# A change to a kernel

A Trainium2 kernel in raw Bass. Each change is traced through the code before it is run; then its result is given, and at the end why.

## The inputs

From the reference program:

~~~python
D_MODEL = 1024
BATCH = 1
SEQ = 512
DEPTH = 2
DEC_BATCH = 8
DEC_SEQ = 8
PAST_LEN = 4096
PAGE_SIZE = 128
N_MIXERS = 2
N_A_LAYERS = (DEPTH + 1) // 2
N_B_LAYERS = DEPTH // 2
HEAD_SIZE = 64
RWKV_HEADS = D_MODEL // HEAD_SIZE
DECAY_LORA = 64
AAA_LORA = 64
GATE_LORA = 128
GN_EPS = 6.4e-4
CONV_WIDTH = 31
LN_EPS = 1e-5
N_KEYS = 128
N_EXPERTS = N_KEYS * N_KEYS
PEER_HEADS = 8
PEER_TOPK = 16
PEER_DQ = 256
PEER_DK_HALF = PEER_DQ // 2
PEER_BLOCK = 128
RMS_EPS = 1e-6
kernel_name = "rwkv7_conformerconv_peer_hybrid_step"
_drawn_inputs = setup_inputs
def setup_inputs(seed: int = 0) -> dict:
    key = jax.random.key(seed)
    ks = iter(jax.random.split(key, 64))
    f32 = jnp.float32
    nrm = lambda shape, scale: jax.random.normal(next(ks), shape, f32) * scale
    D, A, Bn = D_MODEL, N_A_LAYERS, N_B_LAYERS
    H, N = RWKV_HEADS, HEAD_SIZE
    return {
        "x_prompt": nrm((BATCH, SEQ, D), 1.0),
        "x_sample": nrm((DEC_BATCH, DEC_SEQ, D), 1.0),
        "state_wkv": nrm((A, DEC_BATCH, H, N, N), 0.5),
        "state_shift": nrm((A, DEC_BATCH, D), 1.0),
        "state_conv": nrm((Bn, DEC_BATCH, CONV_WIDTH - 1, D), 0.5),
        "rwkv_mu": jax.random.uniform(next(ks), (A, 6, D), f32),
        "rwkv_w_rkv": nrm((A, 3, D, D), D ** -0.5),
        "rwkv_w0": nrm((A, D), 0.5) - 1.0,
        "rwkv_w1": nrm((A, D, DECAY_LORA), D ** -0.5),
        "rwkv_w2": nrm((A, DECAY_LORA, D), 0.5 * DECAY_LORA ** -0.5),
        "rwkv_a0": nrm((A, D), 0.1),
        "rwkv_a1": nrm((A, D, AAA_LORA), D ** -0.5),
        "rwkv_a2": nrm((A, AAA_LORA, D), 0.5 * AAA_LORA ** -0.5),
        "rwkv_g1": nrm((A, D, GATE_LORA), D ** -0.5),
        "rwkv_g2": nrm((A, GATE_LORA, D), GATE_LORA ** -0.5),
        "rwkv_k_k": 0.85 + nrm((A, D), 0.05),
        "rwkv_k_a": 1.0 + nrm((A, D), 0.05),
        "rwkv_r_k": nrm((A, H, N), 0.1),
        "rwkv_ln_w": 1.0 + nrm((A, D), 0.05),
        "rwkv_ln_b": nrm((A, D), 0.01),
        "rwkv_w_o": nrm((A, D, D), D ** -0.5),
        "conv_w_pw1": nrm((Bn, D, 2 * D), D ** -0.5),
        "conv_b_pw1": nrm((Bn, 2 * D), 0.01),
        "conv_w_dw": nrm((Bn, CONV_WIDTH, D), CONV_WIDTH ** -0.5),
        "conv_b_dw": nrm((Bn, D), 0.01),
        "conv_ln_g": 1.0 + nrm((Bn, D), 0.05),
        "conv_ln_b": nrm((Bn, D), 0.01),
        "conv_w_pw2": nrm((Bn, D, D), D ** -0.5),
        "conv_b_pw2": nrm((Bn, D), 0.01),
        "norm_mix": 1.0 + nrm((DEPTH, D), 0.05),
        "norm_ffn": 1.0 + nrm((DEPTH, D), 0.05),
        "peer_w_q": nrm((DEPTH, D, PEER_HEADS * PEER_DQ), D ** -0.5),
        "peer_sub_keys": nrm((DEPTH, PEER_HEADS, 2, N_KEYS, PEER_DK_HALF), PEER_DK_HALF ** -0.5),
        "peer_u": nrm((DEPTH, N_EXPERTS, D), D ** -0.5),
        "peer_v": nrm((DEPTH, N_EXPERTS, D), PEER_HEADS ** -0.5),
        "norm_final": 1.0 + nrm((D,), 0.05),
    }
def setup_inputs(seed=0):
    import zlib
    import numpy as np
    out = dict(_drawn_inputs(seed))
    spreads = {}
    factors = {'rwkv_ln_b': 2.774,
     'conv_b_pw1': 4.516,
     'conv_b_dw': 3.308,
     'conv_ln_b': 4.989,
     'conv_b_pw2': 3.636}
    for name, (base, spread) in spreads.items():
        noise = np.random.default_rng([zlib.crc32(name.encode()), seed]).standard_normal(out[name].shape)
        drawn = base * np.exp(spread * noise) if base else spread * noise
        out[name] = __import__('jax').numpy.asarray(drawn.astype(out[name].dtype))
    for name, factor in factors.items():
        out[name] = (out[name] * factor).astype(out[name].dtype)
    return out
~~~

## The kernel

This version passes the check below. Parts that the changes do not touch are left out, as marked.

~~~python
import concourse.bass as bass
from concourse import mybir
from contextlib import ExitStack
import numpy as np
F32 = mybir.dt.float32
U32 = mybir.dt.uint32
ALU = mybir.AluOpType
ACT = mybir.ActivationFunctionType
AX = mybir.AxisListType
P = 128
D = 1024
C = D // P
T = 512
SB, ST = 8, 8
NS = SB * ST
N = T + NS
HALF = N // 2
NB = T // P
# ... lines 19 to 21 left out
HEADS, TOPK, NKEYS = 8, 16, 128
# ... lines 23 to 30 left out
NPAR = TAP0 + TAPS
class Steps:
    def __init__(self, sem, names, start=0, a_pass_ahead=False):
        self.sem, self.names, self.next = sem, list(names), 0
        self.start = len(self.names) if a_pass_ahead else start
    def value(self, name, i=0):
        return i * len(self.names) + (self.start + self.names.index(name) + 1)
    def all_before(self, i):
        return i * len(self.names) + self.start
    def before(self, name, i):
        assert self.start == len(self.names)
        return i * len(self.names) + (self.names.index(name) + 1)
    def begin(self, engine):
        assert self.start and self.next == 0
        engine.sem_inc(self.sem, self.start)
    def at(self, name):
        assert self.names[self.next] == name, (name, self.names[self.next])
        self.next = (self.next + 1) % len(self.names)
        return self.sem
class Region:
    def __init__(self, tensor, at=0):
        self.tensor, self.at = tensor, at
    def cut(self, *shape, parts=P, dtype=F32):
        n = int(np.prod(shape))
        view = self.tensor[0:parts, self.at:self.at + n]
        self.at += n
        assert self.at <= self.tensor.shape[1], (self.at, self.tensor.shape)
        if dtype != F32:
            view = view.bitcast(dtype)
        if len(shape) == 2:
            view = view.rearrange("p (a b) -> p a b", b=shape[1])
        if len(shape) == 3:
            view = view.rearrange("p (a b c) -> p a b c", b=shape[1], c=shape[2])
        return view
def halves(view):
    return view.rearrange("p (a b) -> p a b", b=HALF)
def of_banks(psum, bank, parts=slice(0, P)):
    return psum[parts, bank:bank + 2, 0:HALF]
def unsq(view, axis, n):
    return view.unsqueeze(axis).to_broadcast(list(view.shape[:axis]) + [n] + list(view.shape[axis:]))
def rmsnorm(nc, K, gain, out, store=None, ahead=()):
    n = K.name()
    act_s = Steps(K.sem(f"{n}_act"), [f"square{c}" for c in range(C)] + ["root"])
    pe_s = Steps(K.sem(f"{n}_pe"), [f"summed{c}" for c in range(C)])
    dve_s = Steps(K.sem(f"{n}_dve"), [f"scaled{c}" for c in range(C)])
# ... lines 76 to 78 left out
    with nc.Block() as block:
        @block.scalar
        def _(act):
            for c in range(C):
                if c >= 2:
                    act.wait_ge(pe_s.sem, pe_s.value(f"summed{c - 2}"))
                act.activation(sq[c % 2], K.x[:, c, :], ACT.Square).then_inc(act_s.at(f"square{c}"), 1)
            act.wait_ge(pe_s.sem, pe_s.value(f"summed{C - 1}"))
            act.activation(halves(root), of_banks(K.ps, 0), ACT.Sqrt,
                                      bias=K.eps[:, 0:1], scale=1.0 / D).then_inc(act_s.at("root"), 1)
        @block.tensor
        def _(pe):
            for c in range(C):
                pe.wait_ge(act_s.sem, act_s.value(f"square{c}"))
                for h in range(2):
                    last = pe.matmul(K.ps[:, h, 0:HALF], K.ones, sq[c % 2][:, h * HALF:(h + 1) * HALF],
                                     start=c == 0, stop=c == C - 1)
                last.then_inc(pe_s.at(f"summed{c}"), 1)
        @block.vector
        def _(dve):
            dve.wait_ge(act_s.sem, act_s.value("root"))
            dve.reciprocal(inv, root)
            dve.drain()
            for c in range(C):
                dve.scalar_tensor_tensor(out=out[:, c, :], in0=K.x[:, c, :],
                                                    scalar=K.par[:, gain, c:c + 1], in1=inv,
                                                    op0=ALU.mult, op1=ALU.mult).then_inc(dve_s.at(f"scaled{c}"), 1)
        @block.sync
        def _(sp):
            for buffer, source, loaded in ahead:
                sp.dma_start(buffer, source).then_inc(loaded, 16)
            if store is not None:
                for c in range(C):
# ... lines 112 to 153 stand in the diff
        @block.sync
        def _(sp):
            pairs = [(K.x, I["x"]), (K.par, I["par"]), (K.cst, I["cst"]), (K.level, I["level"])]
            for dst, src in pairs:
                sp.dma_start(dst, src).then_inc(loaded, 16)
            sp.wait_ge(loaded, 16 * len(pairs))
        @block.gpsimd
        def _(pool):
            for j, eps in enumerate((RMS_EPS, GN_EPS, LN_EPS)):
                pool.memset(K.eps[:, j:j + 1], eps)
def time_mix_inputs(nc, K, I, h, xx, xm, hid_wa, hid_g, loaded):
# ... lines 165 to 169 left out
    dve_s = Steps(K.sem(f"{n}_dve"), mixes)
    pe_s = Steps(K.sem(f"{n}_pe"), [f"used{m}_{k}" for m in (3, 4, 5) for k in range(C)])
    tmp = [K.small[:, 0:N], K.small[:, N:2 * N]]
    with nc.Block() as block:
        @block.sync
        def _(sp):
            sp.wait_ge(rows_ready, 1)
            sp.dma_start(I["o_shift"], new_shift).then_inc(stored, 16)
            sp.wait_ge(stored, 16)
        @block.vector
        def _(dve):
            dve.wait_ge(loaded, 32)
            hs, xs = (v[:, :, T:N].rearrange("p c (b t) -> p c b t", t=ST) for v in (h, xx))
            dve.tensor_tensor(xx[:, :, 1:T], h[:, :, 0:T - 1], h[:, :, 1:T], ALU.subtract)
            dve.tensor_scalar(xx[:, :, 0:1], h[:, :, 0:1], -1.0, None, ALU.mult)
            dve.tensor_tensor(xs[:, :, :, 0], shift, hs[:, :, :, 0], ALU.subtract)
            for c in range(C):
                dve.tensor_tensor(xs[:, c, :, 1:ST], hs[:, c, :, 0:ST - 1], hs[:, c, :, 1:ST], ALU.subtract)
            dve.drain()
            q = 0
            for m in (3, 4, 5):
                for k in range(C):
                    if q >= 2:
                        dve.wait_ge(pe_s.sem, q - 1)
                    dve.scalar_tensor_tensor(out=tmp[q % 2], in0=xx[:, k, :],
                                                        scalar=K.par[:, MU0 + m, k:k + 1], in1=h[:, k, :],
                                                        op0=ALU.mult, op1=ALU.add).then_inc(dve_s.at(f"mixed{m}_{k}"), 1)
                    dve.scalar_tensor_tensor(out=xm[m - 3][:, k, :], in0=xx[:, k, :],
                                             scalar=K.par[:, MU0 + m - 3, k:k + 1], in1=h[:, k, :],
                                             op0=ALU.mult, op1=ALU.add)
                    q += 1
        @block.tensor
        def _(pe):
            pe.wait_ge(loaded, 32)
            q = 0
            for m, part, lo, hi in ((3, slice(0, 64), 0, 64), (4, slice(64, P), 64, 128), (5, slice(0, P), 128, 256)):
                for k in range(C):
                    pe.wait_ge(dve_s.sem, dve_s.value(f"mixed{m}_{k}"))
                    for s in range(2):
                        last = pe.matmul(K.ps[part, 2 * (m - 3) + s, 0:HALF], low[:, k, lo:hi],
                                         tmp[q % 2][:, s * HALF:(s + 1) * HALF],
                                         start=k == 0, stop=k == C - 1)
                    last.then_inc(pe_s.at(f"used{m}_{k}"), 1)
                    q += 1
        @block.scalar
        def _(act):
            act.activation(new_shift[:, :, 0:1], h[:, :, T - 1:T], ACT.Copy)
            act.activation(new_shift[:, :, 1:], h[:, :, T:N].rearrange("p c (b t) -> p c b t", t=ST)[:, :, :, ST - 1],
                           ACT.Copy)
            act.drain().then_inc(rows_ready, 1)
            act.wait_ge(pe_s.sem, pe_s.value(f"used3_{C - 1}"))
            act.activation(halves(hid_wa[0:64, :]), of_banks(K.ps, 0, slice(0, 64)), ACT.Tanh)
            act.wait_ge(pe_s.sem, pe_s.value(f"used4_{C - 1}"))
            act.activation(halves(hid_wa[64:P, :]), of_banks(K.ps, 2, slice(64, P)), ACT.Copy)
            act.wait_ge(pe_s.sem, pe_s.value(f"used5_{C - 1}"))
            act.activation(halves(hid_g), of_banks(K.ps, 4), ACT.Sigmoid)
def wkv(nc, K, I, xm, y_out, hid_wa, hid_g, R, wo_loaded):
# ... lines 227 to 230 left out
    av, v_s, g_s, nrm = f(), f(), f(), f()
# ... lines 232 to 234 left out
    at, rt, bt, kt = (factors[:, j, :] for j in range(4))
    s_at_rt = R.cut(2, NS)
    ba, rk = lprev, sq
    y_s, yc, ysq, sd = e_pos, e_neg, e_prev, nrm
# ... lines 239 to 274 left out
    pe_s = Steps(K.sem("wkv_pe"),
                 ["w", "k", "a", "r", "norm", "v", "g", "bonus", "tok_v", "tok_b", "tok_k"]
                 + [f"gram_{x}{e}" for e in range(2) for x in ("L", "LT", "G", "RB", "RK")]
                 + [f"{x}{l}_{e}" for l in range(1, LEVELS) for x in ("y", "turn", "dXT") for e in range(2)]
                 + ["R0", "s_tok", "s_gram0", "s_gram1", "U0", "Y0", "S0"]
                 + ["s_y1", "R1", "s_d1", "U1", "Y1", "S1"]
# ... lines 281 to 288 left out
    dve_s = Steps(K.sem("wkv_dve"),
                  ["logs", "rk", "factors", "bonus"]
                  + [f"{x}{e}" for e in range(2) for x in ("maskLT", "level0_", "gramG", "gramRB", "gramRK")]
                  + [f"XT{l}_{e}" for l in range(1, LEVELS) for e in range(2)]
                  + ["s_gram", "state0", "s_X1", "state1", "s_X2", "state2", "s_RT", "state3"]
                  + ["s_y", "s_exp", "yc", "s_state", "y"], a_pass_ahead=True)
    pool_s = Steps(K.sem("wkv_pool"), ["s_at_rt"] + [f"co{l}_{e}" for l in range(1, LEVELS) for e in range(2)])
    assert NB == 4 and SLEVELS == 3
    ps = K.ps
# ... lines 298 to 302 left out
    with nc.Block() as block:
# ... lines 304 to 374 left out
                pe.wait_ge(act_s.sem, act_s.value("norm", i))
# ... lines 376 to 513 left out
                pe.wait_ge(act_s.sem, act_s.value("Y", i))
# ... lines 515 to 538 left out
                act.wait_ge(pe_s.sem, pe_s.value("norm", i))
# ... lines 540 to 588 left out
                act.wait_ge(dve_s.sem, dve_s.value("yc", i))
# ... lines 590 to 593 left out
        def _(dve):
            dve_s.begin(dve)
            tt, ts, stt = dve.tensor_tensor, dve.tensor_scalar, dve.scalar_tensor_tensor
            dve.memset(s_state, 0.0).then_inc(zeroed, 1)
            with dve.Fori(0, C) as i:
# ... lines 599 to 617 left out
                dve.wait_ge(act_s.sem, act_s.value("norm", i))
# ... lines 619 to 623 left out
                stt(out=rk, in0=r_s, scalar=prm[:, R_K:R_K + 1], in1=kf, op0=ALU.mult, op1=ALU.mult).then_inc(dve_s.at("rk"), 1)
# ... lines 625 to 631 left out
                tt(bt, ba, e_neg, ALU.mult).then_inc(dve_s.at("factors"), 1)
# ... lines 633 to 635 left out
                tt(halves(bon), of_banks(ps, 6), halves(v_s), ALU.mult).then_inc(dve_s.at("bonus"), 1)
# ... lines 637 to 639 left out
                for e in range(2):
                    dve.wait_ge(pe_s.sem, pe_s.value(f"gram_LT{e}", i))
                    tt(XT[:, e], gram(e, "LT"), unsq(lev(0, 1), 1, NB), ALU.mult).then_inc(dve_s.at(f"maskLT{e}"), 1)
                    dve.drain()
                    tt(XT[:, e], XT[:, e], unsq(K.ident, 1, NB), ALU.add).then_inc(dve_s.at(f"level0_{e}"), 1)
                    for name, dst, mask in (("G", G, K.m_before), ("RB", RB, K.m_upto), ("RK", RK, K.m_upto)):
                        dve.wait_ge(pe_s.sem, pe_s.value(f"gram_{name}{e}", i))
                        tt(dst[:, e], gram(e, name), unsq(mask, 1, NB), ALU.mult).then_inc(dve_s.at(f"gram{name}{e}"), 1)
                dve.wait_ge(stored, i * 64 + 64)
                dve.memset(state, 0.0)
                for l in range(1, LEVELS):
                    for e in range(2):
                        dve.wait_ge(pe_s.sem, pe_s.value(f"dXT{l}_{e}", i))
                        rows = later(XT[:, e].rearrange("p b f -> p (b f)"), l)
                        tt(rows, rows, packed(ps[:, 4 * e + 2, 0:T // 2], l), ALU.add).then_inc(dve_s.at(f"XT{l}_{e}"), 1)
# ... lines 655 to 677 left out
                tt(scoT, sLT, unsq(lev(1, 1)[0:NS, 0:NS], 1, 2), ALU.mult).then_inc(dve_s.at("s_gram"), 1)
# ... lines 679 to 682 left out
                tt(sco, sL, unsq(lev(2, 0)[0:NS, 0:NS], 1, 2), ALU.mult).then_inc(dve_s.at("s_X1"), 1)
                update_state(1)
                dve.wait_ge(pe_s.sem, pe_s.value("s_d2", i))
                tt(sXT, sXT, ps[0:NS, 4, 0:2 * NS].rearrange("p (e f) -> p e f", f=NS), ALU.add).then_inc(dve_s.at("s_X2"), 1)
# ... lines 687 to 694 left out
                tt(sr_tok, s_rows[0:NS, :], ps[0:NS, 4, 0:P], ALU.add).then_inc(dve_s.at("s_RT"), 1)
# ... lines 696 to 698 left out
                dve.tensor_copy(y_s[:, T:N], ps[:, 4, 0:NS]).then_inc(dve_s.at("s_y"), 1)
                tt(u_exp, unsq(su_tok, 1, SB), unsq(K.seq_of[0:NS], 2, P), ALU.mult).then_inc(dve_s.at("s_exp"), 1)
                dve.wait_ge(pe_s.sem, pe_s.value("mean", i))
                stt(out=halves(yc), in0=of_banks(ps, 0), scalar=-1.0 / HD, in1=halves(y_s),
                               op0=ALU.mult, op1=ALU.add).then_inc(dve_s.at("yc"), 1)
# ... lines 704 to 710 left out
                tt(s_state, s_state, unsq(esc[:, 3 * NB:3 * NB + SB], 2, P), ALU.mult).then_inc(dve_s.at("s_state"), 1)
# ... lines 712 to 714 left out
                tt(yc, yc, sd, ALU.mult)
                dve.drain()
                ts(yc, yc, ln[:, 0:1], ln[:, 1:2], ALU.mult, ALU.add)
# ... lines 718 to 724 stand in the diff
                pool.wait_ge(dve_s.sem, dve_s.value("factors", i))
                pool.nop(nofuse=True)
                pool.tensor_copy(s_at_rt, factors[:, 0:2, T:N]).then_inc(pool_s.at("s_at_rt"), 1)
                for l in range(1, LEVELS):
                    for e in range(2):
                        if l == 1:
                            pool.wait_ge(act_s.sem, act_s.value(f"gram_L{e}", i))
                        if l > 2:
                            pool.wait_ge(pe_s.sem, pe_s.value(f"y{l - 2}_{e}", i))
                        pool.tensor_tensor(co[l % 2][e], L[:, e], unsq(lev(l, 0), 1, NB), ALU.mult).then_inc(pool_s.at(f"co{l}_{e}"), 1)
class Tick:
    def __init__(self):
        self.now = -1
# ... lines 738 to 744 stand in the diff
    PICKS = (TOPK, TOPK, TOPK, TOPK, HALFK)
    PHASES = [(layer, half) for layer in range(2) for half in range(2)]
    SEQ = [(p, head, u) for p, (_, half) in enumerate(PHASES) for head in range(HEADS) for u in UNITS[half]]
# ... lines 748 to 754 left out
    R = Region(K.arena)
    h = [R.cut(C, w) for w in WIDTH]
    tok_at, tok = [], []
    for half in range(2):
        tok_at.append(R.at)
        tok.append(R.cut(len(UNITS[half]), D))
    cv = [Region(K.arena, tok_at[half]).cut(C, WIDTH[half]) for half in range(2)]
# ... lines 762 to 777 left out
    wb = [R.cut(C, P) for _ in range(2)]
# ... lines 779 to 789 left out
    bl, small, stored, out_stored = ([K.sem(f"bg_w{j}") for j in range(2)], [K.sem(f"conv_state{j}") for j in range(2)],
                                     K.sem("conv_stored"), K.sem("y_stored"))
    asked = [f"{x}{q}" for q, (p, _) in enumerate(PASSES) for x in (("q0_", "q1_", "s") if p % 2 == 0 else ("q0_", "q1_", "s", "t"))]
    ask_pe, ask_act = Steps(K.sem("ask_pe"), asked), Steps(K.sem("ask_act"), asked)
    over_asked = lambda q: f"{'s' if PASSES[q][0] % 2 == 0 else 't'}{q}"
    each = lambda n, x: [f"{n}.{x}{c}" for c in range(C)]
# ... lines 796 to 803 stand in the diff
             ("flush", "f1B", 1), ("norm", "zB", 1)]
    pe_names, act_names, dve_names = [], [], []
    for kind, n, half in TASKS:
        if kind == "norm":
            act_names += each(n, "square") + [f"{n}.root"]
            pe_names += each(n, "summed")
            dve_names += each(n, "out")
        if kind == "tok":
            act_names += ([f"{n}.twice"] if half else []) + turned(n, half, "copy")
            pe_names += turned(n, half, "copy")
# ... lines 814 to 819 stand in the diff
            dve_names += [f"{n}.{x}{c}" for c in range(C) for x in ("glu", "tapped")]
            dve_names += each(n, "centred") + each(n, "scaled") + each(n, "into_x")
    pe_b, act_b, dve_b = Steps(K.sem("bg_pe"), pe_names), Steps(K.sem("bg_act"), act_names), Steps(K.sem("bg_dve"), dve_names)
    last_out = ("n0A", "n0B", "n1A", "n1B")
    ps = K.ps
    BANK = (5, 6)
    def cols(half):
        return slice(FROM[half], FROM[half] + WIDTH[half])
    def of_unit(u):
        m = P if u < NB else NS
# ... lines 830 to 836 stand in the diff
        if p == 3:
            return t
        t["project"] = t["norm"] + 12
# ... lines 840 to 842 left out
        t["linear"] = t["ln"] + 15
# ... lines 844 to 846 left out
    with nc.Block() as block:
        @block.sync
        def _(sp):
            tick = Tick()
            def load_query(q):
                p, head = PASSES[q]
# ... lines 853 to 858 stand in the diff
                for c in range(C):
# ... lines 860 to 867 stand in the diff
                        if c >= 2:
                            sp.wait_ge(dve_b.sem, dve_b.value(f"{n}.tapped{c - 2}"))
                            sp.wait_ge(stored, 32 * (c - 1))
                        sp.dma_start(uss[c % 2][:, :, 0:PAST], I["state_conv"][c]).then_inc(small[c % 2], 16)
                        if c:
                            store(n, c - 1)
                yield from tick.until(t["conv"] + (C - 1) * t["chunk"] + 5)
                sp.wait_ge(pe_b.sem, pe_b.value(f"{n}.projected{C - 1}"))
                if half:
                    store(n, C - 1)
                for c in range(C):
                    if c >= 2:
# ... lines 880 to 885 stand in the diff
                sp.dma_start(I["o_conv_s"][c], uss[c % 2][:, :, ST:ST + PAST]).then_inc(stored, 16)
            def store_y(n, half, at):
                yield from tick.until(at)
                for c in range(C):
                    sp.wait_ge(dve_b.sem, dve_b.value(f"{n}.out{c}"))
# ... lines 891 to 900 stand in the diff
                work = beside(p)
                for n in range(PHASE_ROW[p], PHASE_ROW[p + 1]):
# ... lines 903 to 915 left out
        def _(pool):
            pool.memset(spare, 0.0).then_inc(row_done, RING)
            for s, (p, head, u) in enumerate(SEQ):
                pool.wait_ge(index_ready, s + 1)
                for j in range(PICKS[u]):
                    g = START[s] + j
                    pool.wait_ge(row_done, g + 1)
                    pool.indirect_dma_start(ring[:, g % RING, :], None, I["uv"][p // 2],
                                            bass.IndirectOffsetOnAxis(ap=idx[:, s % 4, j:j + 1], axis=0)
                                            ).then_inc(here[g % RING], 16)
        @block.tensor
        def _(pe):
            tick = Tick()
            def query(q, j, piece):
                p, head = PASSES[q]
                half = p % 2
                if piece == 0:
                    pe.wait_ge(wl[j], 16 * q + 16)
                    if j == 0 and head == 0:
                        pe.wait_ge(dve_b.sem, dve_b.value(f"{last_out[p]}.out{C - 1}"))
# ... lines 936 to 975 left out
            def norm(n, half, at, free=None):
                for c in range(C):
                    yield from tick.until(at + c // 2)
                    if c == 0 and free:
                        pe.wait_ge(dve_b.sem, dve_b.value(free))
                    pe.wait_ge(act_b.sem, act_b.value(f"{n}.square{c}"))
                    pe.matmul(ps[:, 5, 0:WIDTH[half]], K.ones, cv[half][:, c, :], start=c == 0,
                              stop=c == C - 1).then_inc(pe_b.at(f"{n}.summed{c}"), 1)
            def to_tokens(n, half, at, norm_name):
                yield from tick.until(at)
                pe.wait_ge(dve_b.sem, dve_b.value(f"{norm_name}.out{C - 1}"))
                for i, u in enumerate(UNITS[half]):
                    for e in range(2):
                        r = 2 * i + e
                        yield from tick.until(at + 2 * r + (2 if u == NB else 0))
                        if r >= 2:
                            pe.wait_ge(act_b.sem, act_b.value(f"{n}.copy{r - 2}"))
                        if u == NB:
                            pe.wait_ge(act_b.sem, act_b.value(f"{n}.twice"))
                        for c in range(4):
                            src = h[half][:, 4 * e + c, of_unit(u)[1]] if u < NB else twice[:, 4 * e + c, :]
                            last = pe.transpose(ps[:, BANK[e], c * P:(c + 1) * P], src, K.ident)
                        last.then_inc(pe_b.at(f"{n}.copy{r}"), 1)
            def flush(n, half, at, stage):
                for i, u in enumerate(UNITS[half]):
                    for e in range(2 if u < NB else 1):
                        r = 2 * i + e
                        yield from tick.until(at + 2 * r)
                        pe.wait_ge(staged, STAGES.index((stage, u)) + 1)
                        if r >= 2:
                            pe.wait_ge(dve_b.sem, dve_b.value(f"{n}.added{r - 2}"))
                        for c in range(4):
# ... lines 1008 to 1013 stand in the diff
                total = ps[:, 6 if half == 0 else 4, 0:w]
                def project(c, at):
# ... lines 1016 to 1022 stand in the diff
                    last.then_inc(pe_b.at(f"{n}.projected{c}"), 1)
                def add_up(c):
                    pe.wait_ge(dve_b.sem, dve_b.value(f"{n}.tapped{c}"))
                    return pe.matmul(total, K.ones, cv[half][:, c, :], start=c == 0, stop=c == C - 1)
                yield from tick.until(t["project"])
                pe.wait_ge(dve_b.sem, dve_b.value(f"m1{'AB'[half]}.out{C - 1}"))
# ... lines 1029 to 1036 left out
                yield from tick.until(t["ln"])
                add_up(C - 1).then_inc(pe_b.at(f"{n}.total"), 1)
                for c in range(C):
                    yield from tick.until(t["ln"] + 4 + c // 2)
# ... lines 1041 to 1061 stand in the diff
                x = "AB"[half]
                f = f"f{(p - 1) // 2}{x}"
                yield from flush(f, half, t["flush"], p - 1)
                end = f"{f}.added{rounds(half) - 1}"
                if p == 3:
                    yield from norm(f"z{x}", half, t["norm"], end)
                    return
                yield from norm(f"m1{x}", half, t["norm"], end)
                yield from conv(f"c{x}", half, t)
# ... lines 1071 to 1077 stand in the diff
            for _ in to_tokens("k0A", 0, 0, "n0A"):
                pass
            for row in range(15):
# ... lines 1081 to 1101 left out
        def _(act):
# ... lines 1103 to 1110 left out
            def take_scores(q, name, u, n):
                p, head = PASSES[q]
                act.wait_ge(ask_pe.sem, ask_pe.value(f"{name}{q}"))
                if p >= 2 or head:
                    before = (p, head - 1, u + n - 1) if head else (p - 2, HEADS - 1, u + n - 1)
                    act.wait_ge(topped, SEQ.index(before) + 1)
# ... lines 1117 to 1151 left out
            def stage(p, u):
                s = last_of(p, u)
                act.wait_ge(row_done, RING + START[s] + PICKS[u])
                if u < NB:
                    act.activation(tok[p % 2][:, u % 2, :].rearrange("p (a b) -> p a b", a=2),
                                   ps[:, 2 * (u % 2):2 * (u % 2) + 2, :], ACT.Copy).then_inc(staged, 1)
                else:
                    act.activation(tok[1][:, 2, 0:512], ps[:, 4, :], ACT.Copy).then_inc(staged, 1)
# ... lines 1160 to 1167 stand in the diff
                act.activation(root[:, 0:WIDTH[half]], ps[:, 5, 0:WIDTH[half]], ACT.Sqrt, bias=K.eps[:, 0:1],
                               scale=1.0 / D).then_inc(act_b.at(f"{n}.root"), 1)
            def to_tokens(n, half, at, norm_name):
                yield from tick.until(at)
                if half:
                    act.wait_ge(dve_b.sem, dve_b.value(f"{norm_name}.out{C - 1}"))
                    act.activation(twice.rearrange("p c (e f) -> p c e f", e=2),
                                   unsq(h[1][:, :, 2 * P:2 * P + NS], 2, 2), ACT.Copy).then_inc(act_b.at(f"{n}.twice"), 1)
                for i, u in enumerate(UNITS[half]):
                    for e in range(2):
                        r = 2 * i + e
                        yield from tick.until(at + 2 * r + 3 + (2 if u == NB else 0))
                        act.wait_ge(pe_b.sem, pe_b.value(f"{n}.copy{r}"))
                        act.activation(tok[half][:, i, e * 512:(e + 1) * 512], ps[:, BANK[e], :],
                                       ACT.Copy).then_inc(act_b.at(f"{n}.copy{r}"), 1)
            def conv(n, half, t):
                w = WIDTH[half]
                gate_in = ps[:, 5, w:2 * w] if half == 0 else ps[:, 6, 0:w]
                for c in range(C):
                    yield from tick.until(t["project"] + 6 if c == 0 else t["conv"] + (c - 1) * t["chunk"] + 6)
                    act.wait_ge(pe_b.sem, pe_b.value(f"{n}.projected{c}"))
                    if c:
                        act.wait_ge(dve_b.sem, dve_b.value(f"{n}.glu{c - 1}"))
                    act.activation(sg[:, 0:w], gate_in, ACT.Sigmoid, bias=K.par[:, B_PG, c:c + 1]).then_inc(act_b.at(f"{n}.gated{c}"), 1)
                for c in range(C):
                    yield from tick.until(t["ln"] + 4 + c // 2)
                    act.wait_ge(dve_b.sem, dve_b.value(f"{n}.centred{c}"))
                    act.activation(h[half][:, c, :], cv[half][:, c, :], ACT.Square).then_inc(act_b.at(f"{n}.square{c}"), 1)
                yield from tick.until(t["ln"] + 10)
                act.wait_ge(pe_b.sem, pe_b.value(f"{n}.varied{C - 1}"))
                act.activation(root[:, 0:w], ps[:, 5, 0:w], ACT.Sqrt, bias=K.eps[:, 2:3], scale=1.0 / D).then_inc(act_b.at(f"{n}.root"), 1)
                for c in range(C):
                    yield from tick.until(t["ln"] + 14 + c // 2)
                    act.wait_ge(dve_b.sem, dve_b.value(f"{n}.scaled{c}"))
                    act.activation(cv[half][:, c, :], cv[half][:, c, :], ACT.Silu, bias=K.par[:, CLN_B, c:c + 1],
                                   scale=K.par[:, CLN_G, c:c + 1]).then_inc(act_b.at(f"{n}.silu{c}"), 1)
# ... lines 1204 to 1210 stand in the diff
                x = "AB"[half]
                end = f"f{(p - 1) // 2}{x}.added{rounds(half) - 1}"
                if p == 3:
                    yield from norm(f"z{x}", half, t["norm"], lambda c: end)
                    return
                yield from norm(f"m1{x}", half, t["norm"], lambda c: end)
                yield from conv(f"c{x}", half, t)
# ... lines 1218 to 1224 stand in the diff
            for _ in to_tokens("k0A", 0, 0, "n0A"):
                pass
            for row in range(18):
# ... lines 1228 to 1258 left out
        def _(dve):
            tt, ts, stt = dve.tensor_tensor, dve.tensor_scalar, dve.scalar_tensor_tensor
# ... lines 1261 to 1329 left out
            def dot(s, j):
                p, head, u = SEQ[s]
                g = START[s] + j
                if head == 0 and j == 0 and u in (0, 2):
                    n = ("k0A", "k0B", "k1A", "k1B")[p]
                    dve.wait_ge(act_b.sem, act_b.value(turned(n, p % 2, "copy")[-1]))
# ... lines 1336 to 1339 left out
            def norm(n, half, at, gain):
                w = WIDTH[half]
                yield from tick.until(at + 8)
                dve.wait_ge(act_b.sem, act_b.value(f"{n}.root"))
                dve.reciprocal(inv[:, 0:w], root[:, 0:w])
                dve.drain()
                for c in range(C):
# ... lines 1347 to 1352 stand in the diff
                        r = 2 * i + e
                        yield from tick.until(at + 2 * r + 3)
                        dve.wait_ge(pe_b.sem, pe_b.value(f"{n}.turn{r}"))
                        got = ps[:, BANK[r % 2], :].rearrange("p (c t) -> p c t", t=P)
                        if u < NB:
                            dst = K.x[:, 4 * e:4 * e + 4, of_unit(u)[0]]
                            last = tt(dst, dst, got, ALU.add)
                        else:
                            for k in range(2):
                                dst = K.x[:, 4 * k:4 * k + 4, T:N]
                                last = tt(dst, dst, got[:, :, k * NS:(k + 1) * NS], ALU.add)
                        last.then_inc(dve_b.at(f"{n}.added{r}"), 1)
            def conv(n, half, t):
                w = WIDTH[half]
                def glu(c, up, us):
                    dve.wait_ge(act_b.sem, act_b.value(f"{n}.gated{c}"))
                    how = dict(scalar=K.par[:, B_PA, c:c + 1], op0=ALU.add, op1=ALU.mult)
                    if half == 0:
                        stt(out=up[:, PAST:], in0=ps[:, 5, 0:2 * P], in1=sg[:, 0:2 * P], **how).then_inc(dve_b.at(f"{n}.glu{c}"), 1)
                        dve.drain()
                        dve.tensor_copy(carry[:, c, :], up[:, 2 * P:])
                    else:
# ... lines 1375 to 1379 left out
                        stt(out=us[:, :, PAST:], in0=ps[:, 5, 2 * P:w].rearrange("p (b t) -> p b t", t=ST),
                            in1=sg[:, 2 * P:w].rearrange("p (b t) -> p b t", t=ST), **how).then_inc(dve_b.at(f"{n}.glu{c}"), 1)
# ... lines 1382 to 1394 left out
                for c in range(C):
# ... lines 1396 to 1416 left out
                    last.then_inc(dve_b.at(f"{n}.tapped{c}"), 1)
                at = t["ln"]
                yield from tick.until(at + 3)
                dve.wait_ge(pe_b.sem, pe_b.value(f"{n}.total"))
                ts(mean[:, 0:w], ps[:, 6 if half == 0 else 4, 0:w], 1.0 / D, None, ALU.mult)
                dve.drain()
                for c in range(C):
                    yield from tick.until(at + 3 + c // 4)
                    tt(cv[half][:, c, :], cv[half][:, c, :], mean[:, 0:w], ALU.subtract).then_inc(dve_b.at(f"{n}.centred{c}"), 1)
                yield from tick.until(at + 12)
                dve.wait_ge(act_b.sem, act_b.value(f"{n}.root"))
                dve.reciprocal(root[:, 0:w], root[:, 0:w])
                dve.drain()
# ... lines 1430 to 1444 stand in the diff
                x = "AB"[half]
                yield from flush(f"f{(p - 1) // 2}{x}", half, t["flush"])
                if p == 3:
                    yield from norm(f"z{x}", half, t["norm"], NFIN)
                    return
                yield from norm(f"m1{x}", half, t["norm"], NMIX1)
# ... lines 1451 to 1456 stand in the diff
                for piece in range(4):
                    choose(s, piece)
# ... lines 1459 to 1486 left out
        self.par = sb("par", [P, NPAR, C])
# ... lines 1488 to 1491 left out
        self.bias_cols = sb("bias_cols", [P, 2])
        self.arena = sb("arena", [P, ARENA])
        self.ps = ctx.enter_context(nc.psum_tensor("psum", [P, 8, 512], F32))[:, :, :]
        cut = Region(self.cst)
# ... lines 1496 to 1502 left out
    def sem(self, name):
        return self.ctx.enter_context(self.nc.semaphore(name))
    def name(self):
        self.phases += 1
        return f"phase{self.phases}"
ARENA = 41450
CST_COLS = 5 * P + 2 * NS + SB + TOPK + N + NS
def build(nc, I):
    with ExitStack() as ctx:
        K = Kernel(nc, ctx)
# ... lines 1513 to 1515 left out
        K.small = K.arena[:, ARENA - 4 * N:ARENA]
        load_constants(nc, K, I)
        pair = lambda name: [K.sem(f"{name}_loaded{j}") for j in range(2)]
        wo_loaded = pair("w_o")
        R = Region(K.arena, work)
        xm = [R.cut(C, N) for _ in range(3)]
        hid_wa, hid_g = R.cut(N), R.cut(N)
        X = Region(K.arena, R.at)
        xx = X.cut(C, N)
        K.low, K.shift, K.new_shift = X.cut(C, 2 * P), X.cut(C, SB), X.cut(C, 1 + SB)
# ... lines 1526 to 1534 stand in the diff
    for l in range(LEVELS):
        m = ((t >> (l + 1)) == (s >> (l + 1))) & ((t >> l) % 2 == 1) & ((s >> l) % 2 == 0)
        levels += [m, m.T]
    tn, sn = np.arange(NS)[:, None], np.arange(NS)[None, :]
    same = (tn // ST) == (sn // ST)
    reset = np.ones(N)
    reset[0:T:P] = 0
# ... lines 1542 to 1549 left out
def kernel(**inputs):
# ... lines 1551 to 1563 left out
    par = np.stack(rows).reshape(NPAR, C, P)
# ... lines 1565 to 1594 left out
    I = {k: nc.dram_tensor(f"in_{k}", v.shape, F32, kind="ExternalInput").ap() for k, v in arrays.items()}
    I |= {k: nc.dram_tensor(f"out_{k}", s, F32, kind="ExternalOutput").ap() for k, s in outs.items()}
# ... lines 1597 to 1609 left out
~~~

## The check

Each version is built for the chip and then run in the instruction-level simulator with its race detector on. The run must end, and the outputs must be finite and agree with the reference within bounds. A version can fail by a data race, a semaphore race, a deadlock, NaN or inf, wrong values, a read of memory that it has not written, or a refusal by the build. The simulator fills memory that was never written with NaN and refuses most reads of bytes that still belong to an earlier tile.

## Change 1, to the kernel above

~~~diff
--- before.py
+++ after.py
@@ -112,42 +112,6 @@
                     sp.wait_ge(dve_s.sem, dve_s.value(f"scaled{c}"))
                     sp.dma_start(store[:, c, :], out[:, c, :]).then_inc(stored, 16)
                 sp.wait_ge(stored, 16 * C)
-def linear_into_x(nc, K, weights, src, loaded, bias=None):
-    n = K.name()
-    pe_s = Steps(K.sem(f"{n}_pe"), ["product0", "product1"])
-    dve_s = Steps(K.sem(f"{n}_dve"), ["added0", "added1"], a_pass_ahead=True)
-    with nc.Block() as block:
-        @block.sync
-        def _(sp):
-            with sp.Fori(1, C // 2) as i:
-                for j in range(2):
-                    sp.wait_ge(pe_s.sem, i * 2 + (j - 1))
-                    sp.dma_start(K.w[j], weights[bass.ds(i * 2 + j, 1)].squeeze(0)).then_inc(loaded[j], 16)
-        @block.tensor
-        def _(pe):
-            with pe.Fori(0, C // 2) as i:
-                for j in range(2):
-                    pe.wait_ge(dve_s.sem, dve_s.before(f"added{j}", i))
-                    pe.wait_ge(loaded[j], i * 16 + 16)
-                    for h in range(2):
-                        for k in range(C):
-                            last = pe.matmul(K.ps[:, 2 * j + h, 0:HALF], K.w[j][:, k, :],
-                                             src[:, k, h * HALF:(h + 1) * HALF],
-                                             start=k == 0, stop=k == C - 1)
-                    last.then_inc(pe_s.at(f"product{j}"), 1)
-        @block.vector
-        def _(dve):
-            dve_s.begin(dve)
-            with dve.Fori(0, C // 2) as i:
-                for j in range(2):
-                    dve.wait_ge(pe_s.sem, pe_s.value(f"product{j}", i))
-                    dst = K.x[:, bass.ds(i * 2 + j, 1), :].squeeze(1).rearrange("p (a b) -> p a b", b=HALF)
-                    add = K.bias_cols[:, j:j + 1] if bias is not None else 0.0
-                    if bias is not None:
-                        dve.tensor_copy(add, K.par[:, bias, bass.ds(i * 2 + j, 1)])
-                        dve.drain()
-                    dve.scalar_tensor_tensor(out=dst, in0=of_banks(K.ps, 2 * j), scalar=add,
-                                                        in1=dst, op0=ALU.add, op1=ALU.add).then_inc(dve_s.at(f"added{j}"), 1)
 def load_constants(nc, K, I):
     loaded = K.sem("constants_loaded")
     with nc.Block() as block:
@@ -718,7 +682,9 @@
                 dve.drain()
                 tt(yc, yc, bon, ALU.add)
                 dve.drain()
-                tt(y_out[:, bass.ds(i, 1), :].squeeze(1), yc, g_s, ALU.mult).then_inc(dve_s.at("y"), 1)
+                for y, t in zip(y_out, (slice(0, T // 2), slice(T // 2, N))):
+                    last = tt(y[:, bass.ds(i, 1), :].squeeze(1), yc[:, t], g_s[:, t], ALU.mult)
+                last.then_inc(dve_s.at("y"), 1)
         @block.gpsimd
         def _(pool):
             with pool.Fori(0, C) as i:
@@ -738,7 +704,7 @@
     def until(self, row):
         while self.now < row:
             yield
-def retrieval_and_conv(nc, K, I):
+def retrieval_and_conv(nc, K, I, wo_loaded):
     RING, DIAGS, LEAD = 12, 8, 2
     HALFK = TOPK // 2
     UNITS, WIDTH, FROM = ((0, 1), (2, 3, 4)), (256, 320), (0, 256)
@@ -796,8 +762,8 @@
     rounds = lambda half: 4 if half == 0 else 5
     def turned(n, half, x):
         return [f"{n}.{x}{r}" for r in range(rounds(half) if x != "copy" or half == 0 else 6)]
-    TASKS = [("norm", "n0A", 0), ("tok", "k0A", 0),
-             ("norm", "n0B", 1), ("tok", "k0B", 1),
+    TASKS = [("linear", "wA", 0), ("norm", "n0A", 0), ("tok", "k0A", 0),
+             ("linear", "wB", 1), ("norm", "n0B", 1), ("tok", "k0B", 1),
              ("flush", "f0A", 0), ("norm", "m1A", 0), ("conv", "cA", 0), ("norm", "n1A", 0), ("tok", "k1A", 0),
              ("flush", "f0B", 1), ("norm", "m1B", 1), ("conv", "cB", 1), ("norm", "n1B", 1), ("tok", "k1B", 1),
              ("flush", "f1A", 0), ("norm", "zA", 0),
@@ -814,6 +780,9 @@
         if kind == "flush":
             pe_names += turned(n, half, "turn")
             dve_names += turned(n, half, "added")
+        if kind == "linear":
+            pe_names += each(n, "product")
+            dve_names += each(n, "into_x")
         if kind == "conv":
             pe_names += each(n, "projected") + [f"{n}.total"] + each(n, "varied") + each(n, "product")
             act_names += each(n, "gated") + each(n, "square") + [f"{n}.root"] + each(n, "silu")
@@ -830,7 +799,7 @@
         return slice(u * P, u * P + m), slice(u * P - FROM[u // 2 if u < NB else 1], u * P - FROM[u // 2 if u < NB else 1] + m)
     def times(p):
         if p == 0:
-            return dict(norm=6, tok=30)
+            return dict(linear=4, norm=4 + 3 * C + 4, tok=4 + 3 * C + 18)
         half = (p + 1) % 2
         t = dict(flush=8)
         t["norm"] = t["flush"] + 2 * rounds(half) + 2
@@ -853,6 +822,8 @@
                 if q:
                     sp.wait_ge(ask_pe.sem, ask_pe.value(over_asked(q - 1)))
                 for j in range(2):
+                    if q == 0:
+                        sp.wait_ge(pe_b.sem, pe_b.value(f"wA.product{C - 2 + j}"))
                     sp.dma_start(K.w9[j], I["w_q"][p // 2, 2 * head + j]).then_inc(wl[j], 16)
             def conv_loads(n, half, t):
                 past, loads = half * 2 * C, [0, 0]
@@ -860,8 +831,8 @@
                     yield from tick.until(t["project"] - 8 if c == 0 else t["conv"] + (c - 1) * t["chunk"] + 5)
                     if c:
                         sp.wait_ge(pe_b.sem, pe_b.value(f"{n}.projected{c - 1}"))
-                    elif half:
-                        sp.wait_ge(pe_b.sem, pe_b.value(f"cA.product{C - 1}"))
+                    else:
+                        sp.wait_ge(pe_b.sem, pe_b.value(f"{('wB', 'cA')[half]}.product{C - 1}"))
                     for j in range(2):
                         sp.dma_start(wb[j], I["w_pw1"][2 * c + j]).then_inc(bl[j], 16)
                     if half:
@@ -880,6 +851,12 @@
                         yield from tick.until(t["linear"] + 3 * (c - 2) + 4)
                         sp.wait_ge(pe_b.sem, pe_b.value(f"{n}.product{c - 2}"))
                     sp.dma_start(wb[c % 2], I["w_pw2"][c]).then_inc(bl[c % 2], 16)
+            def output_loads(t):
+                for c in range(C):
+                    if c >= 2:
+                        yield from tick.until(t["linear"] + 3 * (c - 2) + 4)
+                        sp.wait_ge(pe_b.sem, pe_b.value(f"wB.product{c - 2}"))
+                    sp.dma_start(wb[c % 2], I["w_o"][c]).then_inc(bl[c % 2], 16)
             def store(n, c):
                 sp.wait_ge(dve_b.sem, dve_b.value(f"{n}.glu{c}"))
                 sp.dma_start(I["o_conv_p"][c], ups[c % 2][:, 2 * P:2 * P + PAST]).then_inc(stored, 16)
@@ -891,10 +868,15 @@
                     sp.dma_start(I["o_y"][:, c, cols(half)], h[half][:, c, :]).then_inc(out_stored, 16)
             def beside(p):
                 t = times(p)
+                if p == 0:
+                    yield from output_loads(t)
                 if p in (1, 2):
                     yield from conv_loads("cA" if p == 1 else "cB", p - 1, t)
                 if p == 3:
                     yield from store_y("zA", 0, t["norm"] + 14)
+            for c in range(2, C):
+                sp.wait_ge(pe_b.sem, pe_b.value(f"wA.product{c - 2}"))
+                sp.dma_start(K.w[c % 2], I["w_o"][c]).then_inc(wo_loaded[c % 2], 16)
             load_query(0)
             load_query(1)
             for p in range(4):
@@ -1008,6 +990,17 @@
                             at_col = (4 * e + c) * P
                             last = pe.transpose(ps[:, BANK[r % 2], c * P:(c + 1) * P], tok[half][:, i, at_col:at_col + P], K.ident)
                         last.then_inc(pe_b.at(f"{n}.turn{r}"), 1)
+            def linear(n, half, at, src, weights, loaded, before):
+                for c in range(C):
+                    yield from tick.until(at + 3 * c)
+                    if c >= 2:
+                        pe.wait_ge(dve_b.sem, dve_b.value(f"{n}.into_x{c - 2}"))
+                    pe.wait_ge(loaded[c % 2], 16 * (before + c // 2) + 16)
+                    for k in range(C):
+                        yield from tick.until(at + 3 * c + k // 4)
+                        last = pe.matmul(ps[:, BANK[c % 2], 0:WIDTH[half]], weights[c % 2][:, k, :], src[:, k, :],
+                                         start=k == 0, stop=k == C - 1)
+                    last.then_inc(pe_b.at(f"{n}.product{c}"), 1)
             def conv(n, half, t):
                 w = WIDTH[half]
                 gate = ps[:, 5, w:2 * w] if half == 0 else ps[:, 6, 0:w]
@@ -1016,7 +1009,7 @@
                     if c:
                         pe.wait_ge(dve_b.sem, dve_b.value(f"{n}.glu{c - 1}"))
                     for j, out in enumerate((ps[:, 5, 0:w], gate)):
-                        pe.wait_ge(bl[j], 16 * (half * 12 + c) + 16)
+                        pe.wait_ge(bl[j], 16 * (half * 12 + C // 2 + c) + 16)
                         for k in range(C):
                             yield from tick.until(at + 2 * j + k // 4)
                             last = pe.matmul(out, wb[j][:, k, :], h[half][:, k, :], start=k == 0, stop=k == C - 1)
@@ -1041,21 +1034,13 @@
                     pe.wait_ge(act_b.sem, act_b.value(f"{n}.square{c}"))
                     pe.matmul(ps[:, 5, 0:w], K.ones, h[half][:, c, :], start=c == 0,
                               stop=c == C - 1).then_inc(pe_b.at(f"{n}.varied{c}"), 1)
-                for c in range(C):
-                    yield from tick.until(t["linear"] + 3 * c)
-                    if c == 0:
-                        pe.wait_ge(act_b.sem, act_b.value(f"{n}.silu{C - 1}"))
-                    if c >= 2:
-                        pe.wait_ge(dve_b.sem, dve_b.value(f"{n}.into_x{c - 2}"))
-                    pe.wait_ge(bl[c % 2], 16 * (half * 12 + C + c // 2) + 16)
-                    for k in range(C):
-                        yield from tick.until(t["linear"] + 3 * c + k // 4)
-                        last = pe.matmul(ps[:, BANK[c % 2], 0:w], wb[c % 2][:, k, :], cv[half][:, k, :], start=k == 0, stop=k == C - 1)
-                    last.then_inc(pe_b.at(f"{n}.product{c}"), 1)
+                pe.wait_ge(act_b.sem, act_b.value(f"{n}.silu{C - 1}"))
+                yield from linear(n, half, t["linear"], cv[half], wb, bl, half * 12 + C // 2 + C)
             def beside(p):
                 t = times(p)
                 if p == 0:
-                    yield from norm("n0B", 1, t["norm"])
+                    yield from linear("wB", 1, t["linear"], h[1], wb, bl, 0)
+                    yield from norm("n0B", 1, t["norm"], f"wB.into_x{C - 1}")
                     yield from to_tokens("k0B", 1, t["tok"], "n0B")
                     return
                 half = (p + 1) % 2
@@ -1071,7 +1056,9 @@
                 yield from norm(f"n1{x}", half, t["norm2"], f"c{x}.into_x{C - 1}")
                 yield from to_tokens(f"k1{x}", half, t["tok"], f"n1{x}")
             tick.now = 10 ** 6
-            for _ in norm("n0A", 0, 0):
+            for _ in linear("wA", 0, 0, h[0], K.w, wo_loaded, 0):
+                pass
+            for _ in norm("n0A", 0, 0, f"wA.into_x{C - 1}"):
                 pass
             for row in range(15):
                 ask(0, row)
@@ -1160,8 +1147,7 @@
             def norm(n, half, at, x_ready):
                 for c in range(C):
                     yield from tick.until(at + c // 2)
-                    if x_ready(c):
-                        act.wait_ge(dve_b.sem, dve_b.value(x_ready(c)))
+                    act.wait_ge(dve_b.sem, dve_b.value(x_ready(c)))
                     act.activation(cv[half][:, c, :], K.x[:, c, cols(half)], ACT.Square).then_inc(act_b.at(f"{n}.square{c}"), 1)
                 yield from tick.until(at + 6)
                 act.wait_ge(pe_b.sem, pe_b.value(f"{n}.summed{C - 1}"))
@@ -1204,7 +1190,7 @@
             def beside(p):
                 t = times(p)
                 if p == 0:
-                    yield from norm("n0B", 1, t["norm"], lambda c: None)
+                    yield from norm("n0B", 1, t["norm"], lambda c: f"wB.into_x{c}")
                     yield from to_tokens("k0B", 1, t["tok"], "n0B")
                     return
                 half = (p + 1) % 2
@@ -1218,7 +1204,7 @@
                 yield from norm(f"n1{x}", half, t["norm2"], lambda c: f"c{x}.into_x{C - 1}")
                 yield from to_tokens(f"k1{x}", half, t["tok"], f"n1{x}")
             tick.now = 10 ** 6
-            for _ in norm("n0A", 0, 0, lambda c: None):
+            for _ in norm("n0A", 0, 0, lambda c: f"wA.into_x{c}"):
                 pass
             for row in range(18):
                 ask(0, row)
@@ -1347,6 +1333,14 @@
                     yield from tick.until(at + 9 + c // 2)
                     stt(out=h[half][:, c, :], in0=K.x[:, c, cols(half)], scalar=K.par[:, gain, c:c + 1], in1=inv[:, 0:w],
                         op0=ALU.mult, op1=ALU.mult).then_inc(dve_b.at(f"{n}.out{c}"), 1)
+            def linear(n, half, at, bias=None):
+                for c in range(C):
+                    yield from tick.until(at + 3 * c + 4)
+                    dve.wait_ge(pe_b.sem, pe_b.value(f"{n}.product{c}"))
+                    dst = K.x[:, c, cols(half)]
+                    add = 0.0 if bias is None else K.par[:, bias, c:c + 1]
+                    stt(out=dst, in0=ps[:, BANK[c % 2], 0:WIDTH[half]], scalar=add, in1=dst,
+                        op0=ALU.add, op1=ALU.add).then_inc(dve_b.at(f"{n}.into_x{c}"), 1)
             def flush(n, half, at):
                 for i, u in enumerate(UNITS[half]):
                     for e in range(2 if u < NB else 1):
@@ -1430,15 +1424,11 @@
                 for c in range(C):
                     yield from tick.until(at + 13 + c // 4)
                     tt(cv[half][:, c, :], cv[half][:, c, :], root[:, 0:w], ALU.mult).then_inc(dve_b.at(f"{n}.scaled{c}"), 1)
-                for c in range(C):
-                    yield from tick.until(t["linear"] + 3 * c + 4)
-                    dve.wait_ge(pe_b.sem, pe_b.value(f"{n}.product{c}"))
-                    dst = K.x[:, c, cols(half)]
-                    stt(out=dst, in0=ps[:, BANK[c % 2], 0:w], scalar=K.par[:, B_P2, c:c + 1], in1=dst,
-                        op0=ALU.add, op1=ALU.add).then_inc(dve_b.at(f"{n}.into_x{c}"), 1)
+                yield from linear(n, half, t["linear"], B_P2)
             def beside(p):
                 t = times(p)
                 if p == 0:
+                    yield from linear("wB", 1, t["linear"])
                     yield from norm("n0B", 1, t["norm"], NFFN0)
                     return
                 half = (p + 1) % 2
@@ -1451,6 +1441,8 @@
                 yield from conv(f"c{x}", half, t)
                 yield from norm(f"n1{x}", half, t["norm2"], NFFN1)
             tick.now = 10 ** 6
+            for _ in linear("wA", 0, 0):
+                pass
             for _ in norm("n0A", 0, 0, NFFN0):
                 pass
             for s in range(LEAD):
@@ -1526,9 +1518,9 @@
         low_loaded = K.sem("low1_loaded")
         rmsnorm(nc, K, NMIX0, h, ahead=[(K.low, I["low1"], low_loaded), (K.shift, I["shift"], low_loaded)])
         time_mix_inputs(nc, K, I, h, xx, xm, hid_wa, hid_g, low_loaded)
-        wkv(nc, K, I, xm, h, hid_wa, hid_g, R, wo_loaded)
-        linear_into_x(nc, K, I["w_o"], h, wo_loaded)
-        retrieval_and_conv(nc, K, I)
+        Y = Region(K.arena, 0)
+        wkv(nc, K, I, xm, [Y.cut(C, T // 2), Y.cut(C, N - T // 2)], hid_wa, hid_g, R, wo_loaded)
+        retrieval_and_conv(nc, K, I, wo_loaded)
 def constants():
     t, s = np.arange(P)[:, None], np.arange(P)[None, :]
     levels = []
~~~

### Trace

1. The diff in order.
 - `linear_into_x` goes (own block, banks 0 to 3, `K.bias_cols`).
 - `wkv` writes `y` in two pieces, 256 and 320 columns.
 - `retrieval_and_conv` takes `wo_loaded`. TASKS gains `wA` and `wB`, giving `product` names on `bg_pe` and `into_x` names on `bg_dve`.
 - `times(0)` moves.
 - SP: `load_query(0)` waits on `wA.product6/7`; `conv_loads` waits on `wB` or `cA`; `output_loads` fills `wb`; a preamble refills `K.w`.
 - PE and DVE: a shared `linear` on banks 5 and 6; the conv `bl` counts gain `C // 2`; the `silu` wait moves.
 - ACT: `norm` always waits for x.
 - `build` places Y at arena column 0.

2. Layout of y. `Y.cut(C, 256)` takes columns 0 to 2047 and `Y.cut(C, 320)` takes 2048 to 4607. In retrieval, `R = Region(K.arena)` followed by `h = [R.cut(C, w) for w in WIDTH]` cuts the same shapes from 0. So `src=h[0]` and `src=h[1]` read exactly what wkv wrote, one chunk per `i`. The total is C*N = 4608 columns, the size of the old `h` target. The lines that place that `h` are left out.

3. The split multiply. Widths are 256 and 320 on both sides. The inputs are two SBUF tensors on the same partitions, as before. Only the second piece increments `y`. The Trainium skill describes the VectorE queue as strict FIFO, and a semaphore attached to an engine instruction fires on completion; the first piece precedes it. The name `y` still counts once per pass, as `Steps.at` requires.

4. Name order. PE issues wA products, n0A summed, k0A copies, then in phase 0 wB products, n0B, k0B. `pe_names` follows TASKS in that order, so `at` does not assert. DVE issues wA.into_x, n0A.out, wB.into_x, n0B.out, also in order. ACT has no linear names. Conv still uses `product` and `into_x` in its old positions.

5. `K.w` for wA. Chunk c waits for `16 * (0 + c // 2) + 16`: c=0 and 1 need 16, c=2 needs 32, c=7 needs 64. The old code also found the first pair preloaded, since its loop began at `sp.Fori(1, C // 2)`. SP loads c=2 to 7 after `wA.product{c - 2}`, so loads 2, 4, 6 bring sem 0 to 64. Each refill follows the product that waited for the previous count, so two DMAs never share one count in flight. Does the query weight land on `K.w` too early? `sp.wait_ge(pe_b.sem, pe_b.value(f"wA.product{C - 2 + j}"))` holds buffer j until chunks 6 and 7 are consumed. The definition of `w9` is left out.

6. `wb` and `bl`. Phase 0 makes 8 loads, 4 per buffer, ending at 64. wB c=7 waits 16*(0+3)+16 = 64. Conv A projection c=0 waits 16*(0+4+0)+16 = 80, c=7 waits 192. Its linear uses before = 0+4+8 = 12: c=0 waits 208, c=7 waits 256. Conv B projection c=0 waits 16*(12+4)+16 = 272. Loads per buffer are 4, then 8+4 per conv, so all counts agree. Conv A's first load waits for `wB.product7`, and conv B's for `cA.product7`.

7. First trips of the linear. wA c=0 writes bank 5, c=1 bank 6, and c=2 returns to bank 5 after `wA.into_x0`. c=7 waits for `into_x5`. n0A then uses bank 5 with `free` = `wA.into_x7`, which follows every DVE read of both banks. A row of at most 320 fp32 fits one bank.

8. Can wB overwrite bank 5 or 6 while ACT still reads k0A rounds 2 and 3? `linear` has no wait on ACT for c=0 and 1, and `to_tokens` waits only for `copy{r - 2}`. Formerly n0B's `square0` ordered this. What remains is the ask of q=1: PE runs `ask(1, row)` after k0A and before phase 0, and ACT runs its half after its own k0A copies. `asked` lists `q0_`, `q1_`, `s` for both engines, so scoring needs ACT's copied query; ACT is in order, so PE would then follow both copies. SP gives a second path: wB's first load comes after `load_query(2)`, which waits on `over_asked(1)`, that is PE's `s1`. The inner waits are left out; the printed order makes them the natural closure.

9. Is y overwritten early? n0A.out writes h[0] only after `root`, which follows `summed7`, issued by PE behind every wA matmul. n0B.out is likewise behind wB for h[1]. K.x is read by ACT squares only after `into_x{c}` of the same chunk, through the wait that is now unconditional.

10. Phase 0 rows. PE does wB chunk c at 4+3c and DVE adds it at 8+3c; SP refills c at 8+3(c-2) = 2+3c, before PE's row 4+3c. Chunk 7 is added at row 29, n0B starts at 32, its last out is at 32+9+3 = 44, and tokens start at 46. Every wait looks back to an earlier row. The first wB load needs only s1, produced before the row loop.

11. The moved wait in conv. Formerly `silu7` was waited for after `until(t["linear"])`, row ln+15. Now `pe.wait_ge(act_b.sem, act_b.value(f"{n}.silu{C - 1}"))` follows the last `varied` directly, at row ln+7. ACT issues `silu7` at ln+14+3 = ln+17, and DVE's last `scaled` is at ln+14. So PE parks for about ten rows of the other engines instead of about two. Do those rows need PE? The pool's gather of row g+12 needs PE's row g, and RING = 12 covers ten. DIAGS = 8 is smaller: if it is a PE-freed buffer, DVE or ACT must lag it by about two rows to reach ln+17. An ask whose PE step falls in those ten rows, with ACT waiting for it there, would close a cycle. The row loops and `ln` itself are in left-out lines, so no cycle can be shown; the printed ring alone permits the stall.

12. Legality. `scalar_tensor_tensor` takes one PSUM input, one SBUF input, and an immediate 0.0 or a [P,1] scalar. `K.bias_cols` stays allocated and unused, which is harmless. No new SBUF is cut.

13. Weighing. Layout, names, weight counts and bank reuse agree in numbers. The riskiest new memory access is wB's write to banks 5 and 6 behind k0A, closed by ACT's in-order ask of q=1 that PE consumes first. The remaining danger is a deadlock from the earlier `silu` wait, possible but not shown by printed lines. The forecast is a pass, with deadlock as the main alternative.

Verdict before the run: it passes the check (chance of passing: 60 in 100).

### Result

The version deadlocked.

~~~text
DeadlockException: Deadlock detected!
simulate(): machine quiescent with 6 timeline(s) still parked — deadlock:
  Core 0: PE waits for ACT, ACT waits for PE.
  The program has branches, so an instruction said to be still to come may never run.
  Core 0: PE is stuck at I-8886 (EventSemaphore, just before kernel.py:954): bg_act (Sem155) is 54 and must be >= 63. ACT I-14661 (Activation, kernel.py:1184) would add 1, but comes 3 instructions after I-14658, where ACT is stuck; 89 more instructions would add to it.
  Core 0: ACT is stuck at I-14658 (EventSemaphore, just before kernel.py:1104): ask_pe (Sem152) is 50 and must be >= 51. PE I-8893 (Matmult, kernel.py:931) would add 1, but comes 6 instructions after I-8886, where PE is stuck; 61 more instructions would add to it.
  Core 0: PL is stuck at I-3886 (RegisterMove, just before kernel.py:905): row_done (Sem138) is 474 and must be >= 475. PE I-8888 (Matmult, kernel.py:954) would add 1, but comes 2 instructions after I-8886, where PE is stuck; 689 more instructions would add to it.
  Core 0: SP is stuck at I-1773 (DMACopy, kernel.py:827): ask_pe (Sem152) is 50 and must be >= 52. PE I-8893 (Matmult, kernel.py:931) would add 1, but comes 6 instructions after I-8886, where PE is stuck; 61 more instructions would add to it.
  Core 0: DVE is stuck at I-21910 (Reciprocal, kernel.py:1422): bg_act (Sem155) is 54 and must be >= 55. ACT I-14661 (Activation, kernel.py:1184) would add 1, but comes 3 instructions after I-14658, where ACT is stuck; 89 more instructions would add to it.
~~~

## Trying a fix

Step 11 found this cycle. PE's wait for 63 is `cA.silu7`, with `bg_act` at 54, `cA.square7`. ACT stops in `take_scores` at `ask_pe` 51, likely `s14`, which PE issues later. The repair must let PE reach row `t["linear"]` before waiting.

~~~diff
--- before.py
+++ after.py
@@ -1035,4 +1035,5 @@
                     pe.matmul(ps[:, 5, 0:w], K.ones, h[half][:, c, :], start=c == 0,
                               stop=c == C - 1).then_inc(pe_b.at(f"{n}.varied{c}"), 1)
+                yield from tick.until(t["linear"])
                 pe.wait_ge(act_b.sem, act_b.value(f"{n}.silu{C - 1}"))
                 yield from linear(n, half, t["linear"], cv[half], wb, bl, half * 12 + C // 2 + C)
~~~

PE again yields from `ln + 7` to `ln + 15`, issuing the ask and ring rows before it waits, as the passing kernel did. The shared `linear` then finds its row already reached. No count or space changes, and both convolutions use the line. The remaining risk is a fault hidden after `cA`, such as a `bl` count in `cB`; step 6 makes those agree, so a pass is likely. Chance of passing: 91 in 100.

The patched version passed the check.

The run confirms the cure: with the gate ahead of the `silu` wait in the shared `conv`, both convolutions ran to the end with agreeing outputs. It shows nothing of a chip, where the patched version was not run. The gate restores the former order of that wait and gives up no part of the change; the shared `linear` stays. That the 51 is `s14` rests on the left-out order of `PASSES`, as "likely" says.

## Why change 1 failed

The deciding rule comes from the code and the message: a wait blocks everything after it on its engine. Before the change, `tick.until(t["linear"] + 3 * c)` stood ahead of the `silu` wait, so PE issued its interleaved rows first. A chip would hang too: the Trainium skill's hang page lists unsatisfiable semaphore waits as a cause, and its TensorE page lets only LDWEIGHTS move ahead.

The trace in hindsight. Step 11 reached the place, its row figures recount correctly, and it even named the fault. Its "no cycle can be shown" holds for the printed lines, since the row loops are left out. The false step is step 13's, which took a cycle that could not be shown for the less likely case and forecast a pass.

Step 11 also left out a nearer milestone. ACT issues `root` at ln+10, and DVE's `scaled` and ACT's `silu` both hang on it, so one ask that ACT meets between its squares and `root`, with PE's part behind the parked wait, is enough for a cycle. Clearing `RING = 12` does not clear that dependence. The step's remark on `DIAGS = 8` was conditional, and no engine in the message is shown stopped on such a buffer.

Step 10's "Every wait looks back to an earlier row" is false in a harmless point: in n0B, PE's `summed{c}` waits for ACT's `square{c}` of the same row, 32 + c // 2. It also covers phase 0 only; the conv wait looks ahead to ln+17, from ln+7 after the move and from ln+15 in the passing order and in the patched version.

To carry over. When a refactor pulls shared code out of row-interleaved generators, check that each hoisted wait still follows its `tick.until`. If it now precedes the producer's row, look for work behind it on that engine that the producer's engine, or any engine the producer depends on, needs first.
